# A change to a kernel

A Trainium2 kernel in raw Bass. Each change is traced through the code before it is run; then its result is given, and at the end why.

## The inputs

From the reference program:

~~~python
D_MODEL = 1024
BATCH = 1
SEQ = 512
DEPTH = 2
DEC_BATCH = 8
DEC_SEQ = 8
PAST_LEN = 1024
PAGE_SIZE = 128
N_META = 16
N_BRANCH = 4
BRANCH_W = 256
D_FF = 2816
CONV_C = 256
CONV_K = 31
RET_HEADS = 4
RET_DK = 64
RET_DV = 64
GLA_HEADS = 4
GLA_DK = 32
GLA_DV = 64
GLA_RANK = 16
GLA_TAU = 16.0
DIFF_HEADS = 4
DIFF_HD = 32
DIFF_VD = 2 * DIFF_HD
REL_BUCKETS = 32
REL_MAX_DIST = 128
CHUNK = 128
Q_BLOCK = 128
ROPE_BASE = 10000.0
EPS = 1e-6
IN_SIZES = (CONV_C, CONV_C,
            RET_HEADS * RET_DK, RET_HEADS * RET_DK, RET_HEADS * RET_DV, RET_HEADS * RET_DV,
            GLA_HEADS * GLA_DK, GLA_HEADS * GLA_DK, GLA_HEADS * GLA_DV, GLA_HEADS * GLA_DV, GLA_RANK,
            DIFF_HEADS * 2 * DIFF_HD, DIFF_HEADS * 2 * DIFF_HD, DIFF_HEADS * DIFF_VD,
            N_BRANCH * D_MODEL)
N_IN = sum(IN_SIZES)
kernel_name = "hybrid_gated_branch_decoder_step"
~~~

The reference program's inputs, by name, type and shape:

~~~text
x_prompt: float32 [1, 512, 1024]
x_sample: float32 [8, 8, 1024]
cache_k: float32 [2, 80, 128, 4, 64]
cache_v: float32 [2, 80, 128, 4, 64]
page_table: int32 [8, 8]
state_ret: float32 [2, 8, 4, 64, 64]
state_gla: float32 [2, 8, 4, 32, 64]
state_conv: float32 [2, 8, 30, 256]
meta_tokens: float32 [16, 1024]
rel_bias: float32 [32, 4]
norm_ffn1: float32 [2, 1024]
ffn1_gate: float32 [2, 1024, 2816]
ffn1_up: float32 [2, 1024, 2816]
ffn1_down: float32 [2, 2816, 1024]
norm_mix: float32 [2, 1024]
w_in: float32 [2, 1024, 7184]
b_in: float32 [2, 7184]
conv_w: float32 [2, 31, 256]
conv_b: float32 [2, 256]
conv_ln_g: float32 [2, 256]
conv_ln_b: float32 [2, 256]
ret_gn: float32 [2, 4, 64]
gla_alpha_w: float32 [2, 16, 128]
gla_alpha_b: float32 [2, 128]
gla_gn: float32 [2, 4, 64]
q_norm: float32 [2, 32]
k_norm: float32 [2, 32]
lam_q1: float32 [2, 32]
lam_k1: float32 [2, 32]
lam_q2: float32 [2, 32]
lam_k2: float32 [2, 32]
diff_subln: float32 [2, 64]
w_branch: float32 [2, 4, 256, 1024]
w_out: float32 [2, 1024, 1024]
norm_ffn2: float32 [2, 1024]
ffn2_gate: float32 [2, 1024, 2816]
ffn2_up: float32 [2, 1024, 2816]
ffn2_down: float32 [2, 2816, 1024]
~~~

## The kernel

This version passes the check below. Parts that the changes do not touch are left out, as marked.

~~~python
from contextlib import ExitStack
import math
import numpy as np
import concourse.bass as bass
from concourse import mybir
F32 = mybir.dt.float32
F32R = mybir.dt.float32r
U32 = mybir.dt.uint32
I32 = mybir.dt.int32
ALU = mybir.AluOpType
ACT = mybir.ActivationFunctionType
AX_X = mybir.AxisListType.X
ds = bass.ds
P = 128
D, FF, DEPTH = 1024, 2816, 2
KD, KF = D // P, FF // P
NB, NT = 8, 8
META, SEQ = 16, 512
TS = NB * NT
T = TS + META + SEQ
# ... lines 21 to 26 left out
CK = 31
EPS = 1e-6
ATT_SCALE = 32 ** -0.5
NEG = -1e30
RING = 4
WINDOWS = 5
U_FFN1, U_DOWN1 = 0, 2 * KF
U_MIX = U_DOWN1 + 24
U_GATES = U_MIX + 24
U_OUT = U_GATES + 40
U_FFN2 = U_OUT + 8
U_DOWN2 = U_FFN2 + 2 * KF
# ... lines 39 to 47 left out
P_GAIN = 0
# ... lines 49 to 56 left out
P_AW = P_LAM + 4
NP_ = P_AW + P
CONSTS = 6
# ... lines 60 to 72 left out
def split_cols(ap):
    return ap.rearrange("p (h t) -> p h t", h=2)
def build(nc, h_in, wstream, wlow, params, vbias, cache_k, cache_v, page_table, st_ret, st_gla,
# ... lines 76 to 80 left out
    with ExitStack() as ctx:
        def sem(name):
            return ctx.enter_context(nc.semaphore(name))
# ... lines 84 to 91 left out
        hT = keep("hT", [P, KD, T])
        x_hi = keep("x_hi", [P, KD, T], F32R)
        x_lo = keep("x_lo", [P, KD, T], F32R)
        w_raw = keep("w_raw", [P, RING, 8, P])
        w_hi = keep("w_hi", [P, RING, 8, P], F32R)
        w_lo = keep("w_lo", [P, RING, 8, P], F32R)
# ... lines 98 to 100 left out
        tmp = keep("tmp", [P, 2, T])
        gu = keep("gu", [P, 2, T])
        arena_end = at
        fresh = (gu[:, 0, :], gu[:, 1, :], tmp[:, 1, :])
        sum_room = at
        ssum = keep("ssum", [P, 2 * NB * (CK - 1 + NT)])[:, 0:T]
        prm = keep("prm", [P, NP_ - P])
        ones = keep("ones", [P, 3, P])
# ... lines 109 to 135 left out
        n_root = area("n_root", [P, 2, T], 45728)
# ... lines 137 to 178 left out
        hn_root = area("hn_root", [P, 4, T], 0)
# ... lines 180 to 183 left out
        rb = place("rb", [33, 16], F32, arena)
# ... lines 185 to 188 left out
        m_hi = place("m_hi", [P, KD, T], F32R, arena)
        m_lo = place("m_lo", [P, KD, T], F32R, arena + KD * TB)
        d_sg = place("d_sg", [P, 4, T], F32, arena + 2 * KD * TB)
        d_acc = place("d_acc", [P, 2, T], F32, arena + (2 * KD + 4) * TB)
        assert (2 * KD + 6) * TB <= NZ * TB + 15360
# ... lines 194 to 200 stand in the diff
        params_loaded = sem("params_loaded")
        weights_loaded = [sem(f"weights_loaded_{s}") for s in range(RING)]
        weights_high = sem("weights_high")
        weights_low = sem("weights_low")
        units_multiplied = sem("units_multiplied")
# ... lines 206 to 216 stand in the diff
        hidden_high = sem("hidden_high")
        hidden_ready = sem("hidden_ready")
        residual_added = sem("residual_added")
        phases_entered = sem("phases_entered")
        mixers_left = sem("mixers_left")
        mixers_open = sem("mixers_open")
        y_stored = sem("y_stored")
        cleared = []
        def msem(name):
            cleared.append(sem(name))
            return cleared[-1]
# ... lines 228 to 234 left out
        qk_squared, qk_summed, qk_root, qk_normed = (msem(n) for n in ("qk_squared", "qk_summed", "qk_root", "qk_normed"))
# ... lines 236 to 242 left out
        rope_swapped, rope_turned, ret_scaled, ret_blocks, ret_keys, ret_scores, ret_decayed, ret_mixed, ret_evac, ret_update, ret_state = (
            msem(n) for n in ("rope_swapped", "rope_turned", "ret_scaled", "ret_blocks", "ret_keys", "ret_scores",
                              "ret_decayed", "ret_mixed", "ret_evac", "ret_update", "ret_state"))
        ret_spread, ret_s_update, ret_s_state = msem("ret_spread"), msem("ret_s_update"), msem("ret_s_state")
        gla_tables_loaded = msem("gla_tables_loaded")
        alpha_product, alpha_log, gla_summed, gla_exp_b, gla_diff, gla_exp_last, gla_scaled, gla_blocks, gla_keys = (
            msem(n) for n in ("alpha_product", "alpha_log", "gla_summed", "gla_exp_b", "gla_diff", "gla_exp_last",
                              "gla_scaled", "gla_blocks", "gla_keys"))
        lvl_diff, lvl_exp, lvl_ready, lvl_scores, lvl_taken = (msem("level_" + n) for n in ("diff", "exp", "ready", "scores", "taken"))
        gla_mixed, gla_evac, gla_update, gla_state, gla_spread, gla_s_update, gla_s_state = (
            msem("gla_" + n) for n in ("mixed", "evac", "update", "state", "spread", "s_update", "s_state"))
        conv_loaded, conv_tanh, conv_gated, conv_rows, conv_done = (msem("conv_" + n) for n in ("loaded", "tanh", "gated", "rows", "done"))
# ... lines 255 to 260 stand in the diff
            msem(n) for n in ("gate_tanh", "branch_products", "branch_taken", "merged_steps", "merged_high", "merged_ready"))
        nums = [s.num for s in cleared]
        assert nums == list(range(nums[0], nums[0] + len(nums)))
        od_tiles, gla_tiles, ret_tiles, conv_tiles = ([(branch_tiles[n + i], c + i) for i in range(2)]
# ... lines 265 to 273 left out
        def _(sp):
            def load_unit(quad, slot):
                sp.wait_ge(weights_low, 4 * quad + slot + 1)
                sp.dma_start(w_raw[:, slot, :, :], wstream[ds(4 * quad + slot, 1)].rearrange("a p (k m) -> (a p) k m", k=8)
                             ).then_inc(weights_loaded[slot], 16)
            def load_quads(l, first, count):
                with sp.Fori(0, count) as i:
                    for s in range(RING):
                        load_unit(l * QUADS + first + i, s)
            def load_pages(l, b, cache, room, loaded):
# ... lines 284 to 291 stand in the diff
                load_quads(l, 1, U_MIX // RING)
                sp.wait_ge(mixers_open, l + 1)
                sp.sem_inc(phases_entered, 1)
                sp.wait_ge(x_ready, l * 24 + 16)
                sp.sem_inc(phases_entered, 1)
# ... lines 297 to 302 left out
                for p in range(1, 4):
# ... lines 304 to 306 left out
                    sp.wait_ge(sample_pv, p)
                    for b in (2 * p, 2 * p + 1):
                        load_pages(l, b, cache_v, vpage, values_loaded)
                sp.wait_ge(sample_pv, 4)
                sp.sem_inc(mixers_left, 1)
                load_quads(l, 1 + U_GATES // RING, (UNITS - U_GATES) // RING)
            sp.wait_ge(residual_added, 4 + 24 * DEPTH)
            sp.dma_start(y_out, hT[:, :, :]).then_inc(y_stored, 16)
            sp.wait_ge(y_stored, 16)
            for s in range(RING):
# ... lines 317 to 329 stand in the diff
            pl.dma_start(bass.AP(tensor=skewed.tensor, offset=skewed.offset, ap=[[H * SKEW + 1, P], [SKEW, H], [1, SKEW]]),
                         bass.AP(tensor=scratch.tensor, offset=scratch.offset + RL - SKEW, ap=[[0, P], [2 * RL, H], [1, SKEW]])
                         ).then_inc(bias_row_stored, 16)
            pl.wait_ge(bias_row_stored, 32)
            pl.sem_inc(mixers_open, 1)
            with pl.Fori(0, DEPTH) as l:
                pl.wait_ge(mixers_open, l + 1)
                pl.sem_inc(phases_entered, 1)
                pl.wait_ge(x_ready, l * 24 + 16)
                pl.sem_inc(phases_entered, 1)
                pl.dma_start(vb[:, :], vbias[ds(l, 1)].to_broadcast([P, 768])).then_inc(vb_loaded, 16)
# ... lines 341 to 395 left out
                pl.sem_inc(mixers_open, 1)
                pl.wait_ge(x_ready, l * 24 + 24)
                pl.sem_inc(phases_entered, 1)
                pl.dma_start(prm[:, :], params[ds(l + 1, 1), :, 0:NP_ - P].rearrange("a p n -> (a p) n")).then_inc(params_loaded, 16)
            pl.wait_ge(params_loaded, 16 * (DEPTH + 1))
        @block.scalar
        def _(act):
            def split_high(quad, slot):
                act.wait_ge(weights_loaded[slot], 16 * quad + 16)
                act.wait_ge(units_multiplied, 4 * quad + slot + 1)
# ... lines 406 to 431 stand in the diff
                        for u in range(units):
                            pos = j * units + u
                            quad = l * QUADS + first // RING + i * units + pos // RING
                            if u == units - 1:
# ... lines 436 to 442 stand in the diff
                ins.then_inc(scalar_chain, 1)
                act.wait_ge(scalar_chain, chain[0])
            def project(l):
                act.wait_ge(mixers_open, l + 1)
                act.sem_inc(phases_entered, 1)
                act.wait_ge(low_loaded, 16)
                act.activation(low_hi[:, :, :], low_raw[:, :, :], ACT.Copy).then_inc(low_high, 1)
                for c in range(-6, NZ):
# ... lines 451 to 455 left out
                    split_high(quad + 1, slot)
                act.wait_ge(low_product, 1)
                act.activation(split_cols(GL), ps[0:16, 4:6, 0:HALF], ACT.Identity, bias=prm[0:16, P_ZB + NZ:P_ZB + NZ + 1]).then_inc(z_ready, 1)
            def attention_sample():
                for t in range(4 + 1):
                    if t < 4:
                        act.wait_ge(z_ready, NZ + 1)
                        if t >= 2:
                            act.wait_ge(qk_summed, t - 1)
                        act.activation(n_sq[:, t % 2, :], Z[:, t, :], ACT.Square).then_inc(qk_squared, 1)
                    if t >= 1:
# ... lines 467 to 473 stand in the diff
                    act.activation(Z[:, CG + j, :], Z[:, CG + j, :], ACT.Tanh, scale=0.5).then_inc(conv_tanh, 1)
                for j in range(2):
                    act.wait_ge(conv_loaded, 32)
                    act.wait_ge(conv_gated, j + 1)
                    act.activation(ue_s[:, j, :, CK - 1:CK - 1 + NT], glu[:, j, 0:TS].rearrange("p (b t) -> p b t", b=NB),
                                   ACT.Copy, scale=0.5).then_inc(conv_rows, 1)
                    act.activation(ue_p[:, j, CK - 1:CK - 1 + LP], glu[:, j, TS:T], ACT.Copy, scale=0.5).then_inc(conv_rows, 1)
                for p in range(4):
                    act.wait_ge(sample_max, p + 1)
                    act.activation(s_prob[:, :], s_prob[:, :], ACT.Exp, bias=coef[:, 6:7], accum_out=coef[:, 7:8]).then_inc(sample_exp, 1)
# ... lines 484 to 490 left out
            def attention_prompt():
                def exps(x):
# ... lines 493 to 495 left out
                    for i in range(2):
                        act.activation(p_prob[0:n, x % 2, i, 0:ns], p_prob[0:n, x % 2, i, 0:ns], ACT.Exp,
                                       bias=small[0:n, x % 2, i:i + 1], accum_out=small[0:n, x % 2, 2 + i:3 + i]).then_inc(prompt_exp, 1)
# ... lines 499 to 524 left out
            def gla():
# ... lines 526 to 544 left out
                for w in range(WINDOWS):
                    c0, n = window(w)
                    act.wait_ge(gla_mixed, w + 1)
                    act.activation(Z[:, GQ:GQ + 2, c0:c0 + n], ps[:, 6 + w % 2, 0:256].rearrange("p (j c) -> p j c", j=2)[:, :, 0:n],
                                   ACT.Copy).then_inc(gla_evac, 1)
            def head_norms():
                act.wait_ge(lvl_scores, len(level_items))
                for n, c in enumerate((RG, RG + 1, GR, GR + 1)):
                    act.activation(Z[:, TG + n, :], Z[:, c, :], ACT.Tanh, scale=0.5).then_inc(act_tanh, 1)
                def square(i, tile):
                    act.activation(hn_sq[:, i % 4, :], tile, ACT.Square).then_inc(hn_squared, 1)
# ... lines 556 to 574 stand in the diff
                    if n == 4:
                        act.wait_ge(conv_done, 2)
                        for i in range(2):
                            act.activation(hn_root[:, i, :], Z[:, CG + i, :], ACT.Tanh, scale=0.5).then_inc(act_tanh, 1)
                    act.wait_ge(hn_normed, 7)
                    act.wait_ge(br_ready, n + 1)
                    act.activation(br_hi[:, b, :], branch_tiles[b], ACT.Copy).then_inc(br_high, 1)
            def gates(l):
                with act.Fori(0, 2) as i:
                    for mm in range(4):
                        m = i * 4 + mm
                        for n in range(5):
                            pos = mm * 5 + n
                            quad, slot = l * QUADS + U_GATES // RING + i * 5 + pos // RING, pos % RING
                            if n < 4:
                                act.wait_ge(branch_taken, m * 4 + n + 1)
                                unit_done(quad, slot)
                                split_high(quad + 1, slot)
                                act.activation(split_cols(d_sg[:, n, :]), pair(n), ACT.Tanh, scale=0.5, bias=hb[:, ds(m + 8 * n, 1)]).then_inc(gate_tanh, 1)
                            else:
                                act.wait_ge(merged_steps, m * 3 + 3)
# ... lines 596 to 614 stand in the diff
                attention_prompt()
                retention()
                gla()
# ... lines 618 to 627 stand in the diff
                wh = w_hi[:, slot, :, :] if wh is None else wh
                wl = w_lo[:, slot, :, :] if wl is None else wl
                for k in range(blocks[0], blocks[1]):
# ... lines 631 to 637 left out
            def unit_ready(quad, slot):
                pe.wait_ge(weights_low, 4 * quad + slot + 1 + RING)
            def sum_tile(p, mat, tile, start=True, stop=True):
                for half in range(2):
                    mm = pe.matmul(ps[:, 2 * p + half, 0:HALF], mat, tile[:, half * HALF:(half + 1) * HALF], start=start, stop=stop)
                return mm
# ... lines 644 to 650 stand in the diff
                with pe.Fori(0, KF // 2) as i:
                    for j in range(2):
                        quad = l * QUADS + first // RING + i
# ... lines 654 to 659 stand in the diff
                with pe.Fori(0, 2) as i:
                    for j in range(4):
                        pe.wait_ge(residual_added, l * 24 + r0 + i * 4 + j + 1)
                        for u in range(units):
                            pos = j * units + u
                            unit_ready(l * QUADS + first // RING + i * units + pos // RING, pos % RING)
                            products(j, pos % RING, (0, blocks[u]), 8 * u, xh, xl, start=u == 0,
                                     stop=u == units - 1).then_inc(units_multiplied, 1)
            def project(l):
                pe.wait_ge(mixers_open, l + 1)
                pe.sem_inc(phases_entered, 1)
# ... lines 671 to 695 left out
            def attention_sample():
# ... lines 697 to 705 left out
                for p in range(4):
                    if p:
                        pe.wait_ge(sample_max, p)
                    for b2 in range(2):
                        pe.wait_ge(keys_loaded[b2], 16 * PAGES * (p + 1))
                        for j in range(2):
                            r0 = 64 * b2 + 32 * j
# ... lines 713 to 722 left out
                    for b2 in range(2):
                        pe.wait_ge(values_loaded[b2], 16 * PAGES * (p + 1))
                        for j in range(2):
                            r0 = 64 * b2 + 32 * j
# ... lines 727 to 732 left out
            def attention_prompt():
                steps = [(j, h) for j in range(WINDOWS) for h in range(H)]
                def scores(x):
# ... lines 736 to 740 left out
                    for i in range(2):
                        r0 = 32 * (2 * (h % 2) + i)
# ... lines 743 to 751 left out
                for x, (j, h) in enumerate(steps):
# ... lines 753 to 764 left out
                    r0 = 64 * (h % 2)
# ... lines 766 to 770 left out
            def retention():
# ... lines 772 to 784 left out
                def scores(w):
# ... lines 786 to 788 left out
                    for h in range(H):
                        r0 = 64 * (h % 2)
# ... lines 791 to 795 left out
                for w in range(WINDOWS):
# ... lines 797 to 817 left out
                    r0, rows = (64, META) if w == 0 else (0, P)
# ... lines 819 to 828 left out
            def gla():
# ... lines 830 to 857 left out
                for w in range(WINDOWS):
# ... lines 859 to 876 left out
                    r0, rows = (64, META) if w == 0 else (0, P)
# ... lines 878 to 882 left out
            def head_norms():
# ... lines 884 to 886 left out
                for j in range(2):
                    sum_tile(j, ones[:, 1, :], branch_tiles[2 + j]).then_inc(hn_summed, 1)
                for j in range(2):
                    mm = sum_tile(2, ones[:, 0, :], branch_tiles[j], start=j == 0, stop=j == 1)
                mm.then_inc(hn_summed, 1)
                for i, (banks, width, tiles) in enumerate(HEAD_NORMS):
                    pe.wait_ge(hn_squared, i + len(tiles))
# ... lines 894 to 905 stand in the diff
                        m = i * 4 + mm_
                        for n in range(5):
                            pos = mm_ * 5 + n
                            quad, slot = l * QUADS + U_GATES // RING + i * 5 + pos // RING, pos % RING
                            unit_ready(quad, slot)
                            if n < 4:
                                pe.wait_ge(branch_taken, m * 4 + n + 1)
                                products(n, slot, (0, 8), 0, x_hi, x_lo).then_inc(units_multiplied, 1)
# ... lines 914 to 919 left out
                pe.wait_ge(merged_ready, KD)
                pe.drain().then_inc(mixers_left, 1)
            pe.sem_inc(units_multiplied, RING)
            pe.wait_ge(consts_loaded, 16 * CONSTS)
            pe.wait_ge(bias_row_made, 1)
# ... lines 925 to 930 stand in the diff
                pe.wait_ge(hidden_ready, l * 2 * KF + KF)
                pe.sem_inc(phases_entered, 1)
                residual(l, 0, U_DOWN1, DOWN_BLOCKS, hid_hi, hid_lo)
                norm(l, 1)
# ... lines 935 to 941 left out
                residual(l, 8, U_OUT, (8,), m_hi, m_lo)
                norm(l, 2)
                gate_up(l, 1, U_FFN2)
                pe.wait_ge(hidden_ready, l * 2 * KF + 2 * KF)
                pe.sem_inc(phases_entered, 1)
                residual(l, 16, U_DOWN2, DOWN_BLOCKS, hid_hi, hid_lo)
        @block.vector
        def _(v):
            def split_low(quad, slot):
                v.wait_ge(weights_high, 4 * quad + slot + 1)
# ... lines 952 to 1008 stand in the diff
                ins.then_inc(vector_chain, 1)
                v.wait_ge(vector_chain, chain[0])
            def project(l):
                v.wait_ge(mixers_open, l + 1)
                v.sem_inc(phases_entered, 1)
                v.wait_ge(vb_loaded, 16)
                for g in range(3):
                    for w in range(WINDOWS):
# ... lines 1017 to 1021 left out
                        else:
                            unit_done(quad, 2 * g % RING + 1)
                        v.tensor_tensor(V[0:n, w, 256 * g:256 * g + 256], ps[0:n, idx % 8, 0:256], vb[0:n, 256 * g:256 * g + 256], ALU.add).then_inc(v_ready, 1)
                    for s in range(2):
                        split_low(quad + 1, 2 * g % RING + s)
                v.wait_ge(low_high, 1)
                v.tensor_tensor(low_lo[:, :, :], low_raw[:, :, :], low_hi[:, :, :].bitcast(F32), ALU.subtract).then_inc(low_split, 1)
                for c in range(NZ):
                    pos = c + 6
                    split_low(l * QUADS + U_MIX // RING + pos // RING + 1, pos % RING)
            def attention_sample():
                v.tensor_tensor(coef[0:32, 2:4], prm[0:32, P_LAM:P_LAM + 2], prm[0:32, P_LAM + 2:P_LAM + 4], ALU.mult).then_inc(lam_products, 1)
# ... lines 1034 to 1040 stand in the diff
                link(v.tensor_tensor(coef[:, 4:5], coef[:, 3:4], coef[:, 2:3], ALU.subtract))
                link(v.tensor_tensor(coef[:, 4:5], coef[:, 4:5], prm[:, P_LI:P_LI + 1], ALU.subtract))
                v.scalar_tensor_tensor(coef[:, 5:6], coef[:, 1:2], coef[:, 4:5], coef[:, 0:1], ALU.mult, ALU.add)
                link(v.memset(qbd[:, :, :, :], 0.0))
# ... lines 1045 to 1056 left out
                for p in range(4):
# ... lines 1058 to 1060 left out
                    link(v.tensor_tensor_reduce(out=s_prob[:, 0:PAST], in0=ps[:, 0:2, :].rearrange("p b c -> p (b c)"), in1=s_bias[:, 0:PAST],
                                                scale=ATT_SCALE, scalar=-3e38, op0=ALU.add, op1=ALU.max, accum_out=coef[:, 7:8]))
                    link(v.tensor_tensor_reduce(out=s_prob[:, PAST:PAST + TS], in0=ps[:, 2, 0:TS], in1=new_bias[:, p, :],
                                                scale=ATT_SCALE, scalar=coef[:, 7:8], op0=ALU.add, op1=ALU.max, accum_out=coef[:, 6:7]))
# ... lines 1065 to 1086 left out
            def conv_taps(first, end):
# ... lines 1088 to 1090 left out
                for n in range(first, end):
                    k, j, part = taps[n]
# ... lines 1093 to 1104 left out
            def attention_prompt():
                steps = [(j, h) for j in range(WINDOWS) for h in range(H)]
                def biased(x):
# ... lines 1108 to 1114 left out
                    for i in range(2):
                        src = ps[0:n, 2 * i:2 * i + 2, :].rearrange("p b c -> p (b c)")[:, 0:ns]
                        ins = v.tensor_tensor_reduce(out=p_prob[0:n, x % 2, i, 0:ns], in0=src, in1=p_bias[0:n, h, LP - P - t0:LP - P - t0 + ns],
                                                     scale=ATT_SCALE, scalar=-3e38, op0=ALU.add, op1=ALU.max, accum_out=small[0:n, x % 2, 4 + i:5 + i])
# ... lines 1119 to 1123 left out
                for x, (j, h) in enumerate(steps):
# ... lines 1125 to 1129 left out
                    sums = small[0:n, x % 2, 2:4]
# ... lines 1131 to 1137 left out
            def retention():
# ... lines 1139 to 1141 left out
                for t in range(4):
                    a, b = rtmp[:, t % 2, 0, :], rtmp[:, t % 2, 1, :]
                    scale = 1.0 if t < 2 else 64 ** -0.5
# ... lines 1145 to 1275 left out
            def head_norms():
                v.wait_ge(conv_steps, len(taps))
                for i, (tile, banks, width) in enumerate(((2, 0, 64), (3, 1, 64), (0, 2, 256), (1, 2, 256))):
                    v.wait_ge(hn_summed, min(i, 2) + 1)
                    x = split_cols(branch_tiles[tile])
                    v.scalar_tensor_tensor(x, pair(banks), -1.0 / width, x, ALU.mult, ALU.add).then_inc(hn_centered, 1)
                for n, c in enumerate((RG, RG + 1, GR, GR + 1)):
                    v.wait_ge(act_tanh, n + 1)
                    v.scalar_tensor_tensor(Z[:, c, :], Z[:, TG + n, :], 1.0, Z[:, c, :], ALU.add, ALU.mult).then_inc(silu_ready, 1)
                v.tensor_tensor(coef[:, 6:7], prm[:, P_SUB:P_SUB + 1], prm[:, P_LI1:P_LI1 + 1], ALU.mult).then_inc(silu_ready, 1)
                v.wait_ge(silu_ready, 5)
# ... lines 1287 to 1293 stand in the diff
                    ins.then_inc(hn_normed, 1)
                for i in range(7):
                    normed(i)
                v.wait_ge(hn_normed, 7)
                for j in range(2):
                    ins = v.tensor_scalar(Z[:, CG + j, :], Z[:, CG + j, :], prm[:, P_LB + j:P_LB + j + 1], None, ALU.add)
                ins.then_inc(conv_done, 1)
                v.sem_inc(br_ready, 2)
                for b, c in ((4, GR), (5, GR + 1), (2, RG), (3, RG + 1)):
                    v.scalar_tensor_tensor(branch_tiles[b], Z[:, c, :], 0.5, branch_tiles[b], ALU.mult, ALU.mult).then_inc(br_ready, 1)
            def branches():
                def low(n):
# ... lines 1306 to 1309 left out
                for n in range(4):
                    low(n)
                for n in range(2):
                    v.wait_ge(act_tanh, 5 + n)
                    link(v.tensor_scalar(hn_root[:, n, :], hn_root[:, n, :], 1.0, 0.5, ALU.add, ALU.mult))
                    v.tensor_tensor(branch_tiles[n], branch_tiles[n], hn_root[:, n, :], ALU.mult).then_inc(br_ready, 1)
                v.wait_ge(br_ready, 8)
                for n in range(4, 8):
                    low(n)
# ... lines 1319 to 1325 stand in the diff
                        for n in range(4):
                            pos = mm * 5 + n
                            split_low(l * QUADS + U_GATES // RING + i * 5 + pos // RING + 1, pos % RING)
                        pos = mm * 5 + 4
                        quad, slot = l * QUADS + U_GATES // RING + i * 5 + pos // RING, pos % RING
                        for b in range(4):
                            if b < 3:
                                v.wait_ge(branch_products, m * 3 + b + 1)
                            else:
                                unit_done(quad, slot)
# ... lines 1336 to 1339 left out
                            if b:
                                v.wait_ge(branch_taken, m * 4 + b + 1 + 4)
                                v.tensor_tensor(d_acc[:, 0, :], d_acc[:, 0, :], d_acc[:, 1, :], ALU.add).then_inc(merged_steps, 1)
                        split_low(quad + 1, slot)
                        v.wait_ge(merged_steps, m * 3 + 3)
                        v.wait_ge(merged_high, m + 1)
                        v.scalar_tensor_tensor(m_lo[:, ds(m, 1), :], d_acc[:, 0:1, :], 0.5, m_hi[:, ds(m, 1), :].bitcast(F32),
                                               ALU.mult, ALU.subtract).then_inc(merged_ready, 1)
                v.drain().then_inc(mixers_left, 1)
# ... lines 1349 to 1372 stand in the diff
                retention()
                gla()
# ... lines 1375 to 1384 stand in the diff
    pos = np.where(col < TS, PAST + col % NT, col - TS).astype(np.int32)
    inv = f(10000.0) ** (-np.arange(32, dtype=f) / f(32))
    ang = (pos.astype(f)[None, :] * inv[np.arange(P) % 32][:, None]).astype(f)
    rope = np.stack([np.cos(ang), np.sin(ang)], axis=1).astype(f)
# ... lines 1389 to 1428 left out
    ones = np.stack([(b[:, None] == b[None, :]) for b in block_of], axis=1).astype(f)
# ... lines 1430 to 1432 left out
    part = row // 8 % 2
# ... lines 1434 to 1449 left out
def layouts(a):
# ... lines 1451 to 1454 left out
    units = []
    low = np.zeros((DEPTH, P, 8, P), f)
    prm = np.zeros((DEPTH + 1, P, NP_), f)
# ... lines 1458 to 1547 left out
~~~

## The check

Each version is built for the chip and then run in the instruction-level simulator with its race detector on. The run must end, and the outputs must be finite and agree with the reference within bounds. A version can fail by a data race, a semaphore race, a deadlock, NaN or inf, wrong values, a read of memory that it has not written, or a refusal by the build. The simulator fills memory that was never written with NaN and refuses most reads of bytes that still belong to an earlier tile.

## Change 1, to the kernel above

~~~diff
--- before.py
+++ after.py
@@ -194,7 +194,7 @@
         ps = ctx.enter_context(nc.psum_tensor("ps", [P, 8, 512], F32))
         def pair(p):
             return ps[:, 2 * p:2 * p + 2, 0:HALF]
-        h_loaded = sem("h_loaded")
+        h_loaded = [sem(f"h_loaded_{i}") for i in range(4)]
         consts_loaded = sem("consts_loaded")
         bias_row_made = sem("bias_row_made")
         bias_row_stored = sem("bias_row_stored")
@@ -206,11 +206,12 @@
         squared = sem("squared")
         squares_summed = sem("squares_summed")
         square_total = sem("square_total")
-        root_ready = sem("root_ready")
+        log_ready = sem("log_ready")
         inverse_ready = sem("inverse_ready")
         normed = sem("normed")
         x_high = sem("x_high")
         x_ready = sem("x_ready")
+        gate_scaled = sem("gate_scaled")
         tanh_ready = sem("tanh_ready")
         gated = sem("gated")
         hidden_made = sem("hidden_made")
@@ -255,6 +256,7 @@
         hn_summed, hn_centered, hn_squared, hn_totalled, hn_root_ready, hn_normed = (
             msem("head_norm_" + n) for n in ("mean", "centered", "squared", "totalled", "root", "normed"))
         conv_steps, silu_ready = msem("conv_steps"), msem("silu_ready")
+        hn_log_ready = msem("head_norm_log")
         act_tanh, br_ready, br_high, br_split = msem("branch_tanh"), msem("branch_ready"), msem("branch_high"), msem("branch_split")
         mixers_stored = msem("mixers_stored")
         gate_tanh, branch_products, branch_taken, merged_steps, merged_high, merged_ready = (
@@ -284,8 +286,8 @@
                 for pg in range(PAGES):
                     page = sp.value_load(pages[0:1, b * PAGES + pg:b * PAGES + pg + 1], min_val=0, max_val=POOL - 1)
                     sp.dma_start(room[:, b % 2, pg, :], cache[ds(l * POOL + page, 1)].rearrange("a p n -> (a p) n")).then_inc(loaded[b % 2], 16)
-            sp.dma_start(hT[:, :, :], h_in).then_inc(h_loaded, 16)
             for s in range(RING):
+                sp.dma_start(hT[:, 2 * s:2 * s + 2, :], h_in[:, 2 * s:2 * s + 2, :]).then_inc(h_loaded[s], 16)
                 sp.dma_start(w_raw[:, s, :, :], wstream[s].rearrange("p (k m) -> p k m", k=8)).then_inc(weights_loaded[s], 16)
             sp.wait_ge(consts_loaded, 16 * CONSTS)
             with sp.Fori(0, DEPTH) as l:
@@ -317,13 +319,13 @@
                 sp.wait_ge(weights_loaded[s], 16 * (DEPTH * QUADS + 1))
         @block.gpsimd
         def _(pl):
+            pl.dma_start(prm[:, :], params[0][:, 0:NP_ - P]).then_inc(params_loaded, 16)
             pl.dma_start(pages[:, :], page_table).then_inc(consts_loaded, 16)
             pl.dma_start(ones[:, :, :], c_ones).then_inc(consts_loaded, 16)
             pl.dma_start(ident[:, :], c_ident).then_inc(consts_loaded, 16)
             pl.dma_start(coef[:, 0:2], c_coef).then_inc(consts_loaded, 16)
             pl.dma_start(rb[0:33, :], rel_bias).then_inc(consts_loaded, 16)
             pl.dma_start(bucket[0:33, :], c_bucket).then_inc(consts_loaded, 16)
-            pl.dma_start(prm[:, :], params[0][:, 0:NP_ - P]).then_inc(params_loaded, 16)
             pl.wait_ge(bias_row_made, 3)
             pl.dma_start(scratch, brow[:, :]).then_inc(bias_row_stored, 16)
             pl.wait_ge(bias_row_stored, 16)
@@ -406,26 +408,37 @@
                 act.activation(w_hi[:, slot, :, :], w_raw[:, slot, :, :], ACT.Copy).then_inc(weights_high, 1)
             def unit_done(quad, slot):
                 act.wait_ge(units_multiplied, 4 * quad + slot + 1 + RING)
+            def inverse_root(room, sums, width, done):
+                link(act.activation(split_cols(room), sums, ACT.Ln, bias=EPS, scale=1.0 / width))
+                act.activation(room, room, ACT.Exp, scale=-0.5).then_inc(done, 1)
             def norm(l, i):
                 w = l * 3 + i
                 act.wait_ge(square_total, w + 1)
-                act.activation(split_cols(tmp[:, 0, :]), pair(0), ACT.Sqrt, bias=EPS, scale=1.0 / D).then_inc(root_ready, 1)
-                for k in range(KD):
-                    act.wait_ge(normed, 8 * w + k + 1)
-                    act.activation(x_hi[:, k, :], fresh[k % 3], ACT.Copy).then_inc(x_high, 1)
+                room = tmp[:, 0, :] if i == 1 else ssum
+                act.activation(split_cols(room), pair(3), ACT.Ln, bias=EPS, scale=1.0 / D).then_inc(log_ready, 1)
+                act.wait_ge(log_ready, w + 1)
+                act.activation(room, room, ACT.Exp, scale=-0.5).then_inc(inverse_ready, 1)
+                if i == 1:
+                    for k in range(KD):
+                        act.wait_ge(normed, 8 * l + k + 1)
+                        act.activation(x_hi[:, k, :], fresh[k % 3], ACT.Copy).then_inc(x_high, 1)
             def gate_up(l, f, first):
                 with act.Fori(0, KF // 2) as i:
                     for j in range(2):
                         q = l * 2 * KF + f * KF + i * 2 + j
                         quad = l * QUADS + first // RING + i
-                        act.wait_ge(hidden_made, q + 1)
-                        unit_done(quad, 2 * j)
-                        act.activation(split_cols(tmp[:, j, :]), pair(2 * j), ACT.Tanh, scale=0.5).then_inc(tanh_ready, 1)
-                        split_high(quad + 1, 2 * j)
+                        act.wait_ge(weights_loaded[2 * j], 16 * quad + 32)
+                        act.wait_ge(gate_scaled, q + 1)
+                        act.activation(w_hi[:, 2 * j, :, :], w_raw[:, 2 * j, :, :], ACT.Copy).then_inc(weights_high, 1)
+                        act.activation(gu[:, j, :], tmp[:, j, :], ACT.Tanh, scale=0.5).then_inc(tanh_ready, 1)
                         act.wait_ge(hidden_made, q + 3)
                         split_high(quad + 1, 2 * j + 1)
                         act.activation(hid_hi[:, ds(i * 2 + j, 1), :], gu[:, j:j + 1, :], ACT.Copy).then_inc(hidden_high, 1)
-            def residual(l, r0, first, units):
+            def square_and_split(tile, room, gain, out):
+                act.activation(room, tile, ACT.Square).then_inc(squared, 1)
+                if gain is not None:
+                    act.activation(out, tile, ACT.Copy, scale=gain).then_inc(x_high, 1)
+            def residual(l, r0, first, units, gain):
                 with act.Fori(0, 2) as i:
                     for j in range(4):
                         r = l * 24 + r0 + i * 4 + j
@@ -436,7 +449,9 @@
                                 act.wait_ge(residual_added, r + 1 + 4)
                                 act.wait_ge(squares_summed, r + 7)
                             split_high(quad + 1, pos % RING)
-                        act.activation(tmp[:, j % 2:j % 2 + 1, :], hT[:, ds(i * 4 + j, 1), :], ACT.Square).then_inc(squared, 1)
+                        m = i * 4 + j
+                        square_and_split(hT[:, ds(m, 1), :], tmp[:, j % 2:j % 2 + 1, :],
+                                         None if gain is None else prm[:, ds(m + gain, 1)], x_hi[:, ds(m, 1), :])
             chain = [0]
             def link(ins):
                 chain[0] += 1
@@ -467,7 +482,7 @@
                         act.wait_ge(qk_summed, t)
                         if t >= 3:
                             act.wait_ge(qk_normed, t - 2)
-                        act.activation(split_cols(n_root[:, (t - 1) % 2, :]), pair((t - 1) % 2), ACT.Sqrt, bias=EPS, scale=1.0 / 32).then_inc(qk_root, 1)
+                        inverse_root(n_root[:, (t - 1) % 2, :], pair((t - 1) % 2), 32, qk_root)
                 act.wait_ge(lam_sums, 1)
                 act.activation(coef[:, 2:4], ps[:, 7, 0:2], ACT.Exp).then_inc(lam_exps, 1)
                 for j in range(2):
@@ -556,19 +571,26 @@
                 def root(i):
                     banks, width, tiles = HEAD_NORMS[i]
                     act.wait_ge(hn_totalled, i + 1)
-                    act.activation(split_cols(hn_root[:, i % 4, :]), pair(banks), ACT.Sqrt, bias=EPS, scale=1.0 / width).then_inc(hn_root_ready, 1)
+                    act.activation(split_cols(hn_root[:, i % 4, :]), pair(banks), ACT.Ln, bias=EPS, scale=1.0 / width).then_inc(hn_log_ready, 1)
+                def inverse(i):
+                    act.wait_ge(hn_log_ready, i + 1)
+                    act.activation(hn_root[:, i % 4, :], hn_root[:, i % 4, :], ACT.Exp, scale=-0.5).then_inc(hn_root_ready, 1)
                 act.wait_ge(prompt_evac, 10)
                 act.wait_ge(gla_evac, WINDOWS)
                 for i in range(4):
                     square(i, HEAD_NORMS[i][2][0][0])
                 for i in range(4):
                     root(i)
+                for i in range(4):
+                    inverse(i)
                 for i, tile in enumerate((2, 3, 0, 1)):
                     act.wait_ge(hn_centered, i + 1)
                     square(4 + i, branch_tiles[tile])
                 for i in range(4, 7):
                     act.wait_ge(hn_normed, i - 3)
                     root(i)
+                for i in range(4, 7):
+                    inverse(i)
             def branches():
                 act.wait_ge(mixers_stored, 16 * MIXER_STORES)
                 for n, b in enumerate(FINISHED):
@@ -596,19 +618,21 @@
                                 split_high(quad + 1, slot)
                                 act.activation(m_hi[:, ds(m, 1), :], d_acc[:, 0:1, :], ACT.Copy, scale=0.5).then_inc(merged_high, 1)
                 act.drain().then_inc(mixers_left, 1)
-            act.wait_ge(bias_row_stored, 16)
-            act.wait_ge(h_loaded, 16)
-            for s in range(RING):
-                act.wait_ge(weights_loaded[s], 16)
-                act.activation(w_hi[:, s, :, :], w_raw[:, s, :, :], ACT.Copy).then_inc(weights_high, 1)
+            act.wait_ge(params_loaded, 16)
             for m in range(KD):
+                if m % 2 == 0:
+                    act.wait_ge(h_loaded[m // 2], 16)
                 if m >= 2:
                     act.wait_ge(squares_summed, m - 1)
-                act.activation(tmp[:, m % 2, :], hT[:, m, :], ACT.Square).then_inc(squared, 1)
+                square_and_split(hT[:, m, :], tmp[:, m % 2, :], prm[:, P_GAIN + m:P_GAIN + m + 1], x_hi[:, m, :])
+                if m % 2:
+                    act.wait_ge(weights_loaded[m // 2], 16)
+                    act.activation(w_hi[:, m // 2, :, :], w_raw[:, m // 2, :, :], ACT.Copy).then_inc(weights_high, 1)
+            act.wait_ge(bias_row_stored, 16)
             with act.Fori(0, DEPTH) as l:
                 norm(l, 0)
                 gate_up(l, 0, U_FFN1)
-                residual(l, 0, U_DOWN1, 3)
+                residual(l, 0, U_DOWN1, 3, None)
                 norm(l, 1)
                 project(l)
                 attention_sample()
@@ -618,10 +642,12 @@
                 head_norms()
                 branches()
                 gates(l)
-                residual(l, 8, U_OUT, 1)
+                residual(l, 8, U_OUT, 1, P_GAIN + 16)
                 norm(l, 2)
                 gate_up(l, 1, U_FFN2)
-                residual(l, 16, U_DOWN2, 3)
+                act.wait_ge(params_loaded, 16 * (l + 2))
+                act.sem_inc(phases_entered, 1)
+                residual(l, 16, U_DOWN2, 3, P_GAIN)
         @block.tensor
         def _(pe):
             def products(p, slot, blocks, k0, xh, xl, start=True, stop=True, wh=None, wl=None):
@@ -644,7 +670,7 @@
             def norm(l, i):
                 w = l * 3 + i
                 pe.wait_ge(squares_summed, 8 * (w + 1))
-                sum_tile(0, ones[:, 0, :], ssum[:, :]).then_inc(square_total, 1)
+                sum_tile(3, ones[:, 0, :], ssum).then_inc(square_total, 1)
             def gate_up(l, f, first):
                 pe.wait_ge(x_ready, l * 24 + 8 * (2 * f + 1))
                 pe.sem_inc(phases_entered, 1)
@@ -654,6 +680,8 @@
                         pe.wait_ge(hidden_made, l * 2 * KF + f * KF + i * 2 + j + 1)
                         for part in range(2):
                             unit_ready(quad, 2 * j + part)
+                            if j + part == 2:
+                                pe.wait_ge(log_ready, l * 3 + 2 * f + 1)
                             products(2 * j + part, 2 * j + part, (0, 8), 0, x_hi, x_lo).then_inc(units_multiplied, 1)
             def residual(l, r0, first, blocks, xh, xl):
                 units = len(blocks)
@@ -894,12 +922,12 @@
                     if 1 <= i < 4:
                         pe.wait_ge(hn_centered, (1, 2, 4)[i - 1])
                     if i >= 4:
-                        pe.wait_ge(hn_root_ready, i - 3)
+                        pe.wait_ge(hn_log_ready, i - 3)
                     for n in range(len(tiles)):
                         mm = sum_tile(banks, ones[:, 0 if width == 256 else 1, :], hn_sq[:, (i + n) % 4, :], start=n == 0, stop=n == len(tiles) - 1)
                     mm.then_inc(hn_totalled, 1)
             def gates(l):
-                pe.wait_ge(hn_root_ready, 7)
+                pe.wait_ge(hn_log_ready, 7)
                 pe.sem_inc(phases_entered, 1)
                 with pe.Fori(0, 2) as i:
                     for mm_ in range(4):
@@ -925,6 +953,7 @@
             for n, c in enumerate(range(0, RL, 512)):
                 mm = pe.matmul(ps[0:16, 4 + n, 0:min(512, RL - c)], rb[0:33, :], bucket[0:33, c:min(c + 512, RL)], start=True, stop=True)
             mm.then_inc(bias_row_made, 1)
+            pe.wait_ge(bias_row_made, 3)
             with pe.Fori(0, DEPTH) as l:
                 norm(l, 0)
                 gate_up(l, 0, U_FFN1)
@@ -952,57 +981,67 @@
                 v.tensor_tensor(w_lo[:, slot, :, :], w_raw[:, slot, :, :], w_hi[:, slot, :, :].bitcast(F32), ALU.subtract).then_inc(weights_low, 1)
             def unit_done(quad, slot):
                 v.wait_ge(units_multiplied, 4 * quad + slot + 1 + RING)
-            def norm(l, i):
-                w = l * 3 + i
-                v.wait_ge(root_ready, w + 1)
-                if i == 0:
-                    v.wait_ge(params_loaded, 16 * (l + 1))
-                if i != 1:
-                    v.memset(ssum[:, :], 0.0)
-                v.reciprocal(tmp[:, 0, :], tmp[:, 0, :]).then_inc(inverse_ready, 1)
+            def norm(l):
+                w = l * 3 + 1
                 v.wait_ge(inverse_ready, w + 1)
                 def low(k):
-                    v.wait_ge(x_high, 8 * w + k + 1)
-                    v.wait_ge(normed, 8 * w + k + 1)
+                    v.wait_ge(x_high, 24 * l + 8 + k + 1)
+                    v.wait_ge(normed, 8 * l + k + 1)
                     v.tensor_tensor(x_lo[:, k, :], fresh[k % 3], x_hi[:, k, :].bitcast(F32), ALU.subtract).then_inc(x_ready, 1)
                 for k in range(KD):
-                    c = P_GAIN + 8 * i + k
+                    c = P_GAIN + 8 + k
                     if k >= 3:
-                        v.wait_ge(x_ready, 8 * w + k - 2)
+                        v.wait_ge(x_ready, 24 * l + 8 + k - 2)
                     v.scalar_tensor_tensor(fresh[k % 3], hT[:, k, :], prm[:, c:c + 1], tmp[:, 0, :], ALU.mult, ALU.mult).then_inc(normed, 1)
                     if k:
                         low(k - 1)
                 low(KD - 1)
             def gate_up(l, f, first):
+                v.wait_ge(inverse_ready, l * 3 + 2 * f + 1)
+                v.sem_inc(phases_entered, 1)
                 with v.Fori(0, KF // 2) as i:
                     for j in range(2):
                         q = l * 2 * KF + f * KF + i * 2 + j
                         quad = l * QUADS + first // RING + i
+                        unit_done(quad, 2 * j)
+                        v.tensor_tensor(split_cols(tmp[:, j, :]), pair(2 * j), split_cols(ssum), ALU.mult).then_inc(gate_scaled, 1)
+                        split_low(quad + 1, 2 * j)
                         v.wait_ge(tanh_ready, q + 1)
-                        v.scalar_tensor_tensor(split_cols(gu[:, j, :]), split_cols(tmp[:, j, :]), 1.0, pair(2 * j), ALU.add, ALU.mult).then_inc(gated, 1)
-                        split_low(quad + 1, 2 * j)
+                        v.scalar_tensor_tensor(gu[:, j, :], gu[:, j, :], 1.0, tmp[:, j, :], ALU.add, ALU.mult).then_inc(gated, 1)
+                        v.wait_ge(gated, 2 * q + 1)
+                        v.tensor_tensor(gu[:, j, :], gu[:, j, :], ssum, ALU.mult).then_inc(gated, 1)
                         unit_done(quad, 2 * j + 1)
-                        v.wait_ge(gated, q + 1)
+                        v.wait_ge(gated, 2 * q + 2)
                         v.tensor_tensor(split_cols(gu[:, j, :]), split_cols(gu[:, j, :]), pair(2 * j + 1), ALU.mult).then_inc(hidden_made, 1)
                         split_low(quad + 1, 2 * j + 1)
                         v.wait_ge(hidden_made, q + 3)
                         v.wait_ge(hidden_high, q + 1)
                         v.tensor_tensor(hid_lo[:, ds(i * 2 + j, 1), :], gu[:, j:j + 1, :], hid_hi[:, ds(i * 2 + j, 1), :].bitcast(F32), ALU.subtract).then_inc(hidden_ready, 1)
-            def residual(l, r0, first, units, scale):
+                v.memset(ssum, 0.0)
+            def sum_and_split(square, tile, gain, high, low):
+                v.tensor_tensor(ssum, ssum, square, ALU.add).then_inc(squares_summed, 1)
+                if gain is not None:
+                    v.scalar_tensor_tensor(low, tile, gain, high.bitcast(F32), ALU.mult, ALU.subtract).then_inc(x_ready, 1)
+            def residual(l, r0, first, units, scale, gain):
                 with v.Fori(0, 2) as i:
                     for j in range(4):
                         r = l * 24 + r0 + i * 4 + j
+                        m = i * 4 + j
                         for u in range(units):
                             pos = j * units + u
                             quad, slot = l * QUADS + first // RING + i * units + pos // RING, pos % RING
                             if u == units - 1:
                                 unit_done(quad, slot)
-                                tile = hT[:, ds(i * 4 + j, 1), :].rearrange("p a (h t) -> p (a h) t", h=2)
+                                tile = hT[:, ds(m, 1), :].rearrange("p a (h t) -> p (a h) t", h=2)
                                 v.scalar_tensor_tensor(tile, pair(j), scale, tile, ALU.mult, ALU.add).then_inc(residual_added, 1)
                             split_low(quad + 1, slot)
                         v.wait_ge(squared, 9 + r)
                         v.wait_ge(squares_summed, 8 + r)
-                        v.tensor_tensor(ssum[:, :], ssum[:, :], tmp[:, j % 2, :], ALU.add).then_inc(squares_summed, 1)
+                        if gain is not None:
+                            v.wait_ge(residual_added, r + 5)
+                            v.wait_ge(x_high, r + 9)
+                        sum_and_split(tmp[:, j % 2, :], hT[:, ds(m, 1), :], None if gain is None else prm[:, ds(m + gain, 1)],
+                                      x_hi[:, ds(m, 1), :], x_lo[:, ds(m, 1), :])
             chain = [0]
             def link(ins):
                 chain[0] += 1
@@ -1034,7 +1073,6 @@
                 v.tensor_scalar(hb[:, :], prm[:, P_GB:P_GB + 32], 0.5, None, ALU.mult)
                 for t in range(4):
                     v.wait_ge(qk_root, t + 1)
-                    link(v.reciprocal(n_root[:, t % 2, :], n_root[:, t % 2, :]))
                     c = P_QN if t < 2 else P_KN
                     v.scalar_tensor_tensor(Z[:, t, :], Z[:, t, :], prm[:, c:c + 1], n_root[:, t % 2, :], ALU.mult, ALU.mult).then_inc(qk_normed, 1)
                 v.wait_ge(lam_exps, 1)
@@ -1287,7 +1325,6 @@
                 v.wait_ge(hn_centered, 4)
                 def normed(i):
                     v.wait_ge(hn_root_ready, i + 1)
-                    link(v.reciprocal(hn_root[:, i % 4, :], hn_root[:, i % 4, :]))
                     for tile, c in HEAD_NORMS[i][2]:
                         gain = coef[:, 6:7] if i < 2 else prm[:, c:c + 1]
                         ins = v.scalar_tensor_tensor(tile, tile, gain, hn_root[:, i % 4, :], ALU.mult, ALU.mult)
@@ -1319,7 +1356,7 @@
             def gates(l):
                 v.sem_inc(branch_taken, 4)
                 v.wait_ge(mixers_stored, 16 * MIXER_STORES)
-                v.memset(ssum[:, :], 0.0)
+                v.memset(ssum, 0.0)
                 with v.Fori(0, 2) as i:
                     for mm in range(4):
                         m = i * 4 + mm
@@ -1349,24 +1386,26 @@
             v.sem_inc(weights_low, RING)
             v.sem_inc(hidden_made, 2)
             v.sem_inc(residual_added, 4)
-            v.memset(ssum[:, :], 0.0)
-            v.wait_ge(consts_loaded, 16 * CONSTS)
-            v.tensor_scalar(rb[0:32, :], rb[0:32, :], 1.0 / ATT_SCALE, None, ALU.mult).then_inc(bias_row_made, 1)
+            v.memset(ssum, 0.0)
+            for m in range(KD):
+                v.wait_ge(squared, m + 1)
+                v.wait_ge(x_high, m + 1)
+                if m:
+                    v.wait_ge(squares_summed, m)
+                sum_and_split(tmp[:, m % 2, :], hT[:, m, :], prm[:, P_GAIN + m:P_GAIN + m + 1], x_hi[:, m, :], x_lo[:, m, :])
+                if m % 2:
+                    s = m // 2
+                    v.wait_ge(weights_high, s + 1)
+                    v.tensor_tensor(w_lo[:, s, :, :], w_raw[:, s, :, :], w_hi[:, s, :, :].bitcast(F32), ALU.subtract).then_inc(weights_low, 1)
+                if m == 5:
+                    v.wait_ge(consts_loaded, 16 * CONSTS)
+                    v.tensor_scalar(rb[0:32, :], rb[0:32, :], 1.0 / ATT_SCALE, None, ALU.mult).then_inc(bias_row_made, 1)
             v.wait_ge(bias_row_made, 2)
             v.tensor_copy(brow[:, :], ps[0:16, 4:7, :].rearrange("p b c -> p (b c)")[:, 0:RL]).then_inc(bias_row_made, 1)
-            for s in range(RING):
-                v.wait_ge(weights_high, s + 1)
-                v.tensor_tensor(w_lo[:, s, :, :], w_raw[:, s, :, :], w_hi[:, s, :, :].bitcast(F32), ALU.subtract).then_inc(weights_low, 1)
-            for m in range(KD):
-                v.wait_ge(squared, m + 1)
-                if m:
-                    v.wait_ge(squares_summed, m)
-                v.tensor_tensor(ssum[:, :], ssum[:, :], tmp[:, m % 2, :], ALU.add).then_inc(squares_summed, 1)
             with v.Fori(0, DEPTH) as l:
-                norm(l, 0)
                 gate_up(l, 0, U_FFN1)
-                residual(l, 0, U_DOWN1, 3, 0.25)
-                norm(l, 1)
+                residual(l, 0, U_DOWN1, 3, 0.25, None)
+                norm(l)
                 project(l)
                 attention_sample()
                 attention_prompt()
@@ -1375,10 +1414,9 @@
                 head_norms()
                 branches()
                 gates(l)
-                residual(l, 8, U_OUT, 1, 1.0)
-                norm(l, 2)
+                residual(l, 8, U_OUT, 1, 1.0, P_GAIN + 16)
                 gate_up(l, 1, U_FFN2)
-                residual(l, 16, U_DOWN2, 3, 0.25)
+                residual(l, 16, U_DOWN2, 3, 0.25, P_GAIN)
 def constants():
     f = np.float32
     col = np.arange(T)
~~~

### Trace

1. Hunks in order.
- `h_loaded` becomes four semaphores. `root_ready` becomes `log_ready`; `gate_scaled` and `hn_log_ready` are new.
- SP loads `hT` in four two-tile parts. Pool issues the `prm` load first.
- ACT: `norm` uses Ln then Exp on `pair(3)`, with room `ssum` or `tmp[:,0]`. `gate_up` tanh goes into `gu`. `residual` and start-up also write `x_hi`. Head norms become Ln/Exp.
- PE: squares total moves to banks 6-7, with new waits on `log_ready`, `hn_log_ready` and `bias_row_made` 3.
- Vector: `norm` remains only for i=1. `gate_up` scales by `ssum` and clears it at its end. `residual` writes `x_lo`. The norms' reciprocals are gone. Start-up is reordered.

2. Start-up loads. ACT waits `params_loaded` 16, then `h_loaded[m // 2]` 16 at m=0,2,4,6. Each part covers tiles 2s and 2s+1, so tiles 0..7 are covered. Vector reads `hT` and `prm` after `x_high` m+1, which ACT increments after those waits. No unloaded tile is reached.

3. Start-up progress. ACT m=0 and m=1 need nothing from Vector; m=2 waits `squares_summed` 1, m=7 waits 6. Vector m=1 waits `weights_high` 1, which ACT gives right after its m=1. Vector m=5 waits the constants, which Pool issues unconditionally. PE takes `bias_row_made` 1, makes it 2, Vector's copy makes it 3. There is no cycle.

4. `act.wait_ge(bias_row_stored, 16)` moves later. Do the earlier ACT writes touch `brow`? They go to `tmp`, `x_hi`, `w_hi`; the placement of `brow` is left out, so that overlap cannot be settled from the print. `hid_hi` is written only after the wait.

5. Start-up `ssum` on Vector. The new sequence is `v.memset(ssum, 0.0)`, then for m=0 `v.wait_ge(squared, 1)`, `v.wait_ge(x_high, 1)`, then `v.tensor_tensor(ssum, ssum, square, ALU.add)`. Does anything make the add wait for the memset's completion?
- The memset has no `then_inc`.
- `squared` 1 and `x_high` 1 come from ACT's m=0 operations. Those wait only on `params_loaded` and `h_loaded[0]`, both DMA completions unrelated to the memset.
- `if m: v.wait_ge(squares_summed, m)` is skipped for m=0.
- The four `sem_inc` lines precede the memset.
So the add is the next Vector datapath instruction and reads all T columns just written. The Trainium skill's Vector engine page states that the drain does not make a same-engine read-after-write safe, and reports stale tail columns without a semaphore. That is exactly this pair.

6. Was the pair ordered before? The old code put `v.tensor_scalar(rb...).then_inc(bias_row_made, 1)` after the memset and then `v.wait_ge(bias_row_made, 2)`, as well as splits, before the first add. Vector is a FIFO whose completion of the later instruction covered the memset. The diff moves that instruction to m == 5 and the wait behind the loop. The order is lost.

7. The other memsets. At the end of `gate_up`, the following `residual` does `residual_added` on Vector, ACT waits `residual_added` r+5 before its Square, and Vector waits `squared` 9+r before adding. That chain closes it. In `gates`, waits on `merged_steps` and `squared` lie between. Only the start-up memset is bare.

8. Counts across layers. `x_ready` is 8 after start-up, 16 after norm 1, 24 after U_OUT, 32 after U_DOWN2; for l=0 the waits are 8, 16, 24, and for l=1 32, 40, 48. `x_high` in `residual` at r=8 waits 17, with 16 before; at r=16 waits 25, with 24 before; at r=47 waits 56. `normed` counts 8 per layer and is waited as 8l+k+1. `gated` goes 2q+1, 2q+2. All agree.

9. `gate_up`, q=0: PE fills pair 0, Vector multiplies by `ssum` after `inverse_ready` 1, `gate_scaled` 1 releases ACT's `w_hi[0]` and the tanh into `gu[:,0]`. At q=2 `gu[:,0]` is free because Vector waited `hidden_high` 1 before its `hid_lo` read, and that read precedes `gate_scaled` 3. At the last q of a pass the same distances hold. `w_hi` reuse is covered since `gate_scaled` follows `unit_done(quad, 2 * j)`.

10. Banks. ACT's Ln reads 6-7. PE writes `pair(3)` first at j=1, part=1, where `j + part == 2` waits `log_ready` l*3+2f+1, matching w+1. The start-up read of banks 4-6 by the `brow` copy is closed by `pe.wait_ge(bias_row_made, 3)`.

11. `prm` reload. Pool waits `x_ready` l*24+24, after the last U_OUT gain read on both engines. ACT waits `params_loaded` 16*(l+2) before U_DOWN2; Vector inherits it through `x_high`. Closed.

12. Roots and algebra. exp(-0.5 ln(x)) is the inverse root. (tanh+1)·g·inv²·u keeps the 0.25 factor. Head norms: Ln 0..3 then Exp 0..3; Ln 4 waits `hn_normed` 1, already enabled by `hn_root_ready` 1. PE needs only the PSUM read, hence `hn_log_ready`. In `inverse_root` the Ln is linked before the Exp.

13. New operands: ACT Copy with a `[P,1]` pointer scale at a register offset. The Trainium skill allows scale as a per-partition pointer; acceptance by the builder cannot be seen.

14. Weighing. The surrounding code guards same-engine reads after writes with `link` or a wait, such as `v.wait_ge(residual_added, r + 5)`, so the checker is likely to require them. The bare memset-to-add pair in step 5 is met at the very start on every schedule, before any other doubtful place. The forecast is a reported race on `ssum`; a refusal of the pointer scale is the lesser possibility.

Verdict before the run: it fails with a data race (chance of passing: 14 in 100).

### Result

The version failed with a data race.

~~~text
RaceCondition: Single-core race (core 0)
READ(ssum_59) without proper synchronization with prior op WRITE(ssum_59) which is DVE instruction #1, but this READ is only synchronized with DVE instructions through #0.
Prior Instruction I-9963 : DVE Memset out=[dt.float32@ssum_59_set:[[608, 128], [1, 592]]] mode=Const constant=0 
Current Instruction I-9966 : DVE TensorTensor wait:S[x_high]>=1 out=[dt.float32@ssum_59_set:[[608, 128], [1, 592]]] in=[dt.float32@ssum_59_set:[[608, 128], [1, 592]], dt.float32@tmp_57_set:[[1184, 128], [1, 592]]] op=AluOpType.add  update:S[squares_summed]++1
~~~

## Trying a fix

Step 5 already found this fault: Memset I-9963, DVE instruction #1, writes `ssum`; TensorTensor I-9966 reads it after only `x_high` 1. A repair must make Vector wait for the memset itself. A separate semaphore leaves the `squares_summed` counts and the per-layer chain counts alone.

~~~diff
--- before.py
+++ after.py
@@ -213,4 +213,5 @@
         x_ready = sem("x_ready")
         gate_scaled = sem("gate_scaled")
+        sum_cleared = sem("sum_cleared")
         tanh_ready = sem("tanh_ready")
         gated = sem("gated")
@@ -1387,5 +1388,6 @@
             v.sem_inc(hidden_made, 2)
             v.sem_inc(residual_added, 4)
-            v.memset(ssum, 0.0)
+            v.memset(ssum, 0.0).then_inc(sum_cleared, 1)
+            v.wait_ge(sum_cleared, 1)
             for m in range(KD):
                 v.wait_ge(squared, m + 1)
~~~

The first add now follows the memset's completion, and `sum_cleared` rises once and never changes an existing count. The later `ssum` memsets are closed through `residual_added` and `squared`. One more semaphore must fit, which is likely but rests partly on lines left out. The early stop may have hidden a second fault in the layer loop or the values. A pass is the likelier outcome. Chance of passing: 77 in 100.

The patched version passed the check.

The run confirms that the start-up race is gone and that the check finds no second fault; the patched version was not run on a chip. The patch cures the fault: the m=0 add now depends on the memset's completion. The failing add did not wait for `x_high` 1 alone: the code also makes it wait for `squared` 1, and neither depends on the memset. A wait for the memset itself is also not the only repair: a wait that covers the completion of a later Vector instruction would do, as the `rb` scaling did before the change. It spends one semaphore and lets Vector wait before its first add. The memsets in `gate_up` and `gates` passed unchanged, as step 7 expected.

## Why change 1 failed

The deciding rule is on the Trainium skill's Vector engine page: queue order does not make a same-engine read-after-write safe. Before the change, the `rb` scaling's increment and `v.wait_ge(bias_row_made, 2)` covered the earlier memset.

On a chip. Harm is unclear. The page measured scalar operands and a tail copy. This add reads all 592 columns from the first, after waits that last as long as DMA loads. Not run.

The trace in hindsight. The forecast was right, and its cause is the reported one; steps 5 and 6 decided it. Two statements in step 5 are false. "The four `sem_inc` lines precede the memset": three are printed, for `weights_low`, `hidden_made` and `residual_added`. "That is exactly this pair": the page's stale columns came from a copy of a tile's tail, while this add reads the whole row after cross-engine waits. Step 4 rested on the left-out placement of `brow`, and step 13 left the builder's acceptance of the pointer scale open. The patched version keeps both, so the build accepts the scale and the check found no `brow` conflict.

To carry over. When start-up work is reordered, list the instructions whose semaphore also covered an unsignalled write on the same engine, and check that the first reader, with the waits that its first pass really takes, still depends on that write's completion.
